# A change to a kernel

A Trainium2 kernel in raw Bass. Each change is traced through the code before it is run; then its result is given, and at the end why.

## The inputs

From the reference program:

~~~python
D_MODEL = 1024
BATCH = 1
SEQ = 512
DEPTH = 1
CHUNK = 64
EPS = 1e-6
D_MIX = D_MODEL
ATT_HEADS = 8
ATT_KV_HEADS = 2
ATT_HEAD_DIM = 64
ATT_REP = ATT_HEADS // ATT_KV_HEADS
WINDOW = 128
WIN_CHUNKS = WINDOW // CHUNK
ATT_WIDTH = ATT_HEADS * ATT_HEAD_DIM
KV_WIDTH = ATT_KV_HEADS * ATT_HEAD_DIM
SGU_WIDTH = D_MIX - ATT_WIDTH
SGU_GROUPS = 4
SGU_GROUP_DIM = SGU_WIDTH // SGU_GROUPS
SGU_LEN = 128
IN_WIDTH = ATT_WIDTH + 2 * KV_WIDTH + 2 * SGU_WIDTH
PEER_HEADS = 8
N_KEYS = 128
N_EXPERTS = N_KEYS * N_KEYS
PEER_TOPK = 16
D_KEY = 256
D_HALF = D_KEY // 2
PEER_TOKEN_BLOCK = 128
kernel_name = "hybrid_swa_sink_gmlp_peer_block"
_drawn_inputs = setup_inputs
def setup_inputs(seed: int = 0) -> dict:
    key = jax.random.key(seed)
    ks = jax.random.split(key, 20)
    D = D_MODEL
    nrm = lambda k, shape, s: jax.random.normal(k, shape, jnp.float32) * s
    gain = lambda k: 1.0 + nrm(k, (DEPTH, D), 0.05)
    return {
        "x": nrm(ks[0], (BATCH, SEQ, D), 1.0),
        "c": nrm(ks[1], (BATCH, D), 1.0),
        "w_ada": nrm(ks[2], (DEPTH, D, 6 * D), 0.5 * D ** -0.5),
        "b_ada": nrm(ks[3], (DEPTH, 6 * D), 0.01),
        "g_pre_mix": gain(ks[4]),
        "g_post_mix": gain(ks[5]),
        "g_pre_ffn": gain(ks[6]),
        "g_post_ffn": gain(ks[7]),
        "w_in": nrm(ks[8], (DEPTH, D, IN_WIDTH), D ** -0.5),
        "attn_sinks": nrm(ks[9], (DEPTH, ATT_HEADS), 1.0),
        "sgu_norm": 1.0 + nrm(ks[10], (DEPTH, SGU_WIDTH), 0.05),
        "sgu_w": nrm(ks[11], (DEPTH, SGU_GROUPS, SGU_LEN, SGU_LEN), SGU_LEN ** -0.5),
        "sgu_b": 1.0 + nrm(ks[12], (DEPTH, SGU_GROUPS, SGU_LEN), 0.1),
        "w_out": nrm(ks[13], (DEPTH, D_MIX, D), D_MIX ** -0.5),
        "peer_query": nrm(ks[14], (DEPTH, D, PEER_HEADS * D_KEY), D ** -0.5),
        "peer_keys": nrm(ks[15], (DEPTH, PEER_HEADS, 2, N_KEYS, D_HALF), D_HALF ** -0.5),
        "peer_down": nrm(ks[16], (DEPTH, N_EXPERTS, D), D ** -0.5),
        "peer_up": nrm(ks[17], (DEPTH, N_EXPERTS, D), D ** -0.5),
    }
def setup_inputs(seed=0):
    import zlib
    import numpy as np
    out = dict(_drawn_inputs(seed))
    spreads = {}
    factors = {'g_post_ffn': 4.136, 'attn_sinks': 4.288}
    for name, (base, spread) in spreads.items():
        noise = np.random.default_rng([zlib.crc32(name.encode()), seed]).standard_normal(out[name].shape)
        drawn = base * np.exp(spread * noise) if base else spread * noise
        out[name] = __import__('jax').numpy.asarray(drawn.astype(out[name].dtype))
    for name, factor in factors.items():
        out[name] = (out[name] * factor).astype(out[name].dtype)
    return out
~~~

## The kernel

This version passes the check below. Parts that the changes do not touch are left out, as marked.

~~~python
from contextlib import ExitStack
import concourse.bass as bass
from concourse import mybir
F32 = mybir.dt.float32
F32R = mybir.dt.float32r
U32 = mybir.dt.uint32
ALU = mybir.AluOpType
ACT = mybir.ActivationFunctionType
AXX = mybir.AxisListType.X
P = 128
D = 1024
T = 512
KT = D // P
NB = T // P
HEADS, KV_HEADS, HD = 8, 2, 64
CHUNK = 64
ATT = HEADS * HD
KVW = KV_HEADS * HD
SGU = D - ATT
# ... lines 20 to 25 left out
KEYS = 128
TILES = KEYS
EPS = 1e-6
LOWEST = -3.0e38
ADA_COLUMN_A = [2, 3, 0, 1]
ADA_ROW_1 = [4, 5]
ADA_COLUMN_B = [8, 9, 6, 7]
ADA_ROW_2 = [10, 11]
ADA_ORDER = ADA_COLUMN_A + ADA_ROW_1 + ADA_COLUMN_B + ADA_ROW_2
ADA_SLOTS = 3
# ... lines 36 to 42 stand in the diff
TD = GB * P
PICKS = PH * TOPK
OUTS = 2 * GB
GROUP = 2
class Chain:
    def __init__(self, eng, sem):
        self.eng, self.sem, self.base, self.n = eng, sem, 0, 0
    def mark(self, ins):
        ins.then_inc(self.sem, 1)
        self.n += 1
    def wait(self):
        self.eng.wait_ge(self.sem, self.base + self.n)
    def link(self, ins):
        self.mark(ins)
        self.wait()
    def enter(self, turn, per_turn):
        self.before, self.per_turn = self.base + self.n, per_turn
# ... lines 60 to 63 left out
class Region:
    def __init__(self, nc, start, limit):
        self.nc, self.at, self.limit = nc, start, limit
    def __call__(self, name, shape, dt=F32):
        size = 4
        for n in shape:
            size *= n
        t = self.nc.alloc_sbuf_tensor_at(name, [P] + list(shape), dt, offset=self.at)
        self.at += -(-size // 32) * 32
        assert self.at <= self.limit, (name, self.at - self.limit)
        return t
def build_block(nc, x, c, w_ada, b_ada, g_pre_mix, g_post_mix, g_pre_ffn, g_post_ffn, w_in, attn_sinks,
                sgu_norm, sgu_w, sgu_b, w_out, peer_query, peer_keys, peer_down, peer_up, out):
    ctx = ExitStack()
    with ctx:
        def sem(name):
            return ctx.enter_context(nc.semaphore(name))
        base, limit = -(-nc.sbuf_base // 32) * 32, nc.sbuf_usable_end
# ... lines 82 to 87 stand in the diff
        scale2 = kept("scale2", [KT])
        ssq = kept("ssq", [32])
        root = kept("root", [32])
        svsum = kept("svsum", [NB])
        x1 = kept("x1", [NB, D])
        gg2 = kept("gg2", [D])
# ... lines 94 to 96 left out
        ids = kept("ids", [PICKS], U32)
        gate3 = kept("gate3", [PICKS])
        h2_at = kept.at
        h2hi = kept("h2hi", [KT, T], F32R)
# ... lines 101 to 106 stand in the diff
        catT = r("catT", [KT, T])
        xn1 = Region(nc, catT_at, rest_at)("xn1", [NB, D])
        r = Region(nc, rest_at, limit)
        gg1 = r("gg1", [D])
# ... lines 111 to 116 left out
        ada = [r(f"ada{i}", [KT, 512]) for i in range(ADA_SLOTS)]
        kT = r("kT", [HTW])
        v = r("v", [NB, KVW])
        vs = r("vs", [NB, KVW])
# ... lines 121 to 134 stand in the diff
        r = Region(nc, hT_at, w_in_at)
        s_sb = [r(f"s_sb{i}", [HEADS, P]) for i in range(2)]
        pT = [r(f"pT{i}", [HEADS, P]) for i in range(2)]
        r = Region(nc, w_in_at, ada_at)
        w_out_sb = r("w_out_sb", [KT, D])
        gp1 = r("gp1", [D])
        gp2 = r("gp2", [D])
# ... lines 142 to 165 left out
        r = Region(nc, rest_at, w_in_at)
        pickT = r("pickT", [3, TD])
        onehot2 = [r(f"onehot2_{i}", [TB, KEYS]) for i in range(2)]
# ... lines 169 to 183 stand in the diff
        alo = [[r(f"alo{g}{i}", [TD], F32R) for i in range(GROUP)] for g in range(2)]
        junk = r("junk", [D])
        rows_d = [r(f"rows_d{i}", [D]) for i in range(4)]
        rows_u = [r(f"rows_u{i}", [D]) for i in range(4)]
        idx_d = [r(f"idx_d{i}", [1], U32) for i in range(4)]
        idx_u = [r(f"idx_u{i}", [1], U32) for i in range(4)]
# ... lines 190 to 195 stand in the diff
        out_v = out[0].rearrange("(b p) d -> b p d", p=P)
        ada_v = w_ada[0].rearrange("(k p) n -> p k n", p=P)
# ... lines 198 to 201 left out
        down_v = peer_down[0].rearrange("(n p) d -> n p d", p=P)
        up_v = peer_up[0].rearrange("(n p) d -> n p d", p=P)
        def row(ap):
            return ap.broadcast_to([P] + list(ap.shape[1:]))
        def one(view, n):
            return view[bass.ds(n, 1)].rearrange("o p m -> (o p) m")
        rows_in, misc_in, w_in_in, w_out_in = sem("rows_in"), sem("misc_in"), sem("w_in_in"), sem("w_out_in")
        x_in = [sem(f"x_in{i}") for i in range(NB)]
        ada_in = [sem(f"ada_in{i}") for i in range(ADA_SLOTS)]
        gp_in, keys_in = sem("gp_in"), sem("keys_in")
        wq_in = [sem(f"wq_in{i}") for i in range(2)]
        stored = [sem(f"stored{i}") for i in range(2)]
        down_in = [sem(f"down_in{i}") for i in range(2)]
        up_in = [sem(f"up_in{i}") for i in range(2)]
# ... lines 216 to 224 stand in the diff
        act_silu, act_ss, act_root, act_h1, act_z, act_sv = (
            sem(n) for n in ("act_silu", "act_ss", "act_root", "act_h1", "act_z", "act_sv"))
        act_s, act_exp, act_pt, act_o = (sem(n) for n in ("act_s", "act_exp", "act_pt", "act_o"))
        act_keys, act_h2, act_wq, act_q, act_sc, act_gexp, act_pick, act_g = (
            sem(n) for n in ("act_keys", "act_h2", "act_wq", "act_q", "act_sc", "act_gexp", "act_pick", "act_g"))
# ... lines 230 to 237 stand in the diff
            sem(n) for n in ("dve_mix", "dve_x1", "dve_xn2", "dve_htmp", "dve_h2"))
        dve_top, dve_pair, dve_sel, dve_bsub, dve_pick, dve_hot = (
            sem(n) for n in ("dve_top", "dve_pair", "dve_sel", "dve_bsub", "dve_pick", "dve_hot"))
        dve_dlo, dve_act, dve_alo, dve_y = (sem(n) for n in ("dve_dlo", "dve_act", "dve_alo", "dve_y"))
# ... lines 242 to 248 stand in the diff
            sp.dma_start(rows[ROW_C:ROW_C + KT, :], c.rearrange("o (k p) -> (o k) p", p=P)).then_inc(rows_in, 16)
            sp.dma_start(rows[ROW_B:ROW_B + 48, :], b_ada.rearrange("o (k p) -> (o k) p", p=P)).then_inc(rows_in, 16)
            sp.dma_start(rows[ROW_G1:ROW_G1 + KT, :], g_pre_mix.rearrange("o (k p) -> (o k) p", p=P)).then_inc(rows_in, 16)
            sp.dma_start(rows[ROW_G2:ROW_G2 + KT, :], g_pre_ffn.rearrange("o (k p) -> (o k) p", p=P)).then_inc(rows_in, 16)
# ... lines 253 to 259 stand in the diff
            for n in range(4):
                load_ada(n)
            for q in range(4):
                two = slice(2 * q, 2 * q + 2)
                sp.dma_start(w_in_sb[:, two, ATT:], w_in_v[:, two, ATT:]).then_inc(w_in_in, 16)
            for k in range(KT):
                for s in range(2):
# ... lines 267 to 282 stand in the diff
            for s in range(2):
                load_wq(0, s)
            with sp.Fori(1, PH) as h:
                for s in range(2):
# ... lines 287 to 313 stand in the diff
            sp.wait_ge(out_done, 16 * NB)
# ... lines 315 to 326 stand in the diff
            gp.wait_ge(zeros_ok, 2)
            gp.memset(wT[CHUNK:P, :, 0:CHUNK], 0.0).then_inc(zeros_ok, 1)
            def split_wq(h):
                for s in range(2):
                    gp.wait_ge(act_wq, 2 * h + s + 1)
                    gp.tensor_tensor(wqlo[s][:], wq[s][:], wqhi[s][:].bitcast(F32), ALU.subtract).then_inc(pool_wq, 1)
            def weigh_hits(h):
                gp.wait_ge(dve_pair, 2 * h + 2)
                for s in range(2):
                    gp.tensor_tensor(hit[s][:], hit[s][:],
                                     topf[:, s].unsqueeze(2).broadcast_to([P, NB, TOPK, TOPK]),
                                     ALU.mult).then_inc(pool_hit, 1)
            split_wq(0)
            with gp.Fori(1, PH) as h:
# ... lines 341 to 348 stand in the diff
                ch.link(gp.tensor_copy(idx[k][:], ids[:, bass.ds(n, 1)]))
                gp.nop(nofuse=True)
                return gp.indirect_dma_start(rows_[k][:], None, table[0], bass.IndirectOffsetOnAxis(ap=idx[k][:, 0:1], axis=0))
            def gather_up(n, k, first=False):
                if not first:
                    gp.wait_ge(dve_add, n - 3)
                gather(rows_u, peer_up, idx_u, n, k).then_inc(rows_u_in[k], 16)
            def turn(i, first=False, second=False):
                for k in range(4):
                    n = 4 * i + k
                    if not first:
                        gather_up(n - 4, k, first=second)
                        gp.wait_ge(dve_dot, n - 3)
                    gather(rows_d, peer_down, idx_d, n, k).then_inc(rows_d_in[k], 16)
                    gp.wait_ge(act_uhi, n + 1)
                    g, s = k // 2, k % 2
                    gp.tensor_tensor(ulo[g][s][:], up[s][:], uhi[g][s][:].bitcast(F32), ALU.subtract).then_inc(pool_ulo, 1)
# ... lines 366 to 374 left out
        def _(act):
            act.dma_start(sgw[:], sgu_w[0].rearrange("g i j -> i g j")).then_inc(misc_in, 16)
            act.dma_start(gg1[:], row(b_ada[:, 2 * D:3 * D])).then_inc(misc_in, 16)
            act.dma_start(gg2[:], row(b_ada[:, 5 * D:6 * D])).then_inc(misc_in, 16)
            act.dma_start(sgub[:].rearrange("p g i -> p (g i)"), row(sgu_b.rearrange("o g i -> o (g i)"))).then_inc(misc_in, 16)
            act.dma_start(sgun[:], row(sgu_norm)).then_inc(misc_in, 16)
            act.dma_start(sinks[:], row(attn_sinks)).then_inc(misc_in, 16)
            act.wait_ge(rows_in, 64)
            act.activation(rows[0:KT, :], rows[0:KT, :], ACT.Silu).then_inc(act_silu, 1)
            for b in range(NB):
                act.wait_ge(x_in[b], 16)
                act.activation(xn1[:, b, :], x1[:, b, :], ACT.Square, accum_out=ssq[:, b:b + 1]).then_inc(act_ss, 1)
            act.wait_ge(dve_ms, 1)
            act.activation(root[:, 0:NB], ssq[:, 0:NB], ACT.Sqrt).then_inc(act_root, 1)
            act.wait_ge(dve_mod, 1)
            act.wait_ge(zeros_ok, 3)
            for j in range(1, KT, 2):
                act.wait_ge(pe_h1, j + 1)
                act.activation(hT[:, j, CHUNK:], bank[1 + j % 4][:], ACT.Identity,
# ... lines 394 to 400 stand in the diff
                    act.activation(uT[:, m - Z_U, :], got[:], ACT.Gelu).then_inc(act_z, 1)
                elif m == Z_K:
                    act.activation(kT[:, CHUNK:], got[:], ACT.Copy).then_inc(act_z, 1)
                elif m < Z_V:
                    act.activation(qT[:, m - Z_Q, :], got[:], ACT.Copy, scale=HD ** -0.5).then_inc(act_z, 1)
                else:
                    dst = v if m == Z_V else vs
                    act.activation(dst[:].rearrange("p b n -> p (b n)"), got[:], ACT.Copy).then_inc(act_z, 1)
# ... lines 409 to 415 left out
            act.wait_ge(dve_ms, 2)
# ... lines 417 to 494 left out
            for b in range(GB):
                if b >= 2:
                    act.wait_ge(stored[b % 2], 16)
                with act.Fori(0, P // (2 * TB)) as i:
                    for u in range(2):
                        for s in range(2):
                            act.wait_ge(pe_g, b * 32 + 4 * i + 2 * u + s + 1)
                            act.activation(
# ... lines 503 to 510 stand in the diff
                    act.activation(dhi[s][:, 4 * k:4 * k + 4, :].rearrange("p k e -> p (k e)"), bank[k][:],
                                   ACT.Copy).then_inc(act_dhi, 1)
            def tile(i, g, s, first=False, second=False, last=False):
# ... lines 514 to 516 left out
                if not first and not second:
                    act.wait_ge(pe_u, OUTS * (i - 1))
# ... lines 519 to 524 stand in the diff
                act.wait_ge(dve_act, n + 1)
                act.activation(ahi[g][s][:], acts[s][:], ACT.Copy).then_inc(act_ahi, 1)
# ... lines 527 to 545 left out
            for b in range(NB):
                act.wait_ge(dve_y, OUTS * (TILES // 2)) if b < GB else act.wait_ge(dve_add, PICKS)
                act.activation(junk[:], y[:, b, :], ACT.Square, accum_out=ssq[:, 24 + b:25 + b]).then_inc(act_ss, 1)
                act.wait_ge(act_ss, NB + 3 * NB + b + 1)
            act.wait_ge(dve_ms, 3 + 2 * NB)
            act.activation(root[:, 16:20], ssq[:, 24:28], ACT.Sqrt).then_inc(act_root, 1)
        @block.vector
        def _(ve):
            ch = Chain(ve, dve)
            def mean_square(dst, src, width):
                return ve.tensor_scalar(dst, src, 1.0 / width, EPS, ALU.mult, ALU.add)
# ... lines 557 to 563 stand in the diff
            ch.link(ve.tensor_copy(wT[0:CHUNK, :, :], got[0:CHUNK]))
            ve.tensor_copy(wT[CHUNK:P, :, CHUNK:P], got[CHUNK:P, :, CHUNK:P]).then_inc(dve_wT, 1)
            ve.wait_ge(act_ss, NB)
            mean_square(ssq[:, 0:NB], ssq[:, 0:NB], D).then_inc(dve_ms, 1)
            ve.wait_ge(act_root, 1)
            ch.link(ve.reciprocal(root[:, 0:NB], root[:, 0:NB]))
            for b in range(NB):
                ve.tensor_scalar(xn1[:, b, :], x1[:, b, :], root[:, b:b + 1], None, ALU.mult).then_inc(dve_xn1, 1)
            def add_bias(first):
                ch.mark(ve.tensor_tensor(modc[:, first:first + KT], bank[0][:, first:first + KT],
                                         columns[:, ROW_B + first:ROW_B + first + KT], ALU.add))
# ... lines 575 to 581 stand in the diff
            make_scale(scale1, SC1, ROW_G1).then_inc(dve_mod, 1)
            ve.wait_ge(dve_mod, 1)
            for j in range(0, KT, 2):
# ... lines 585 to 599 stand in the diff
            def softmax_front(b):
                s = s_sb[b % 2]
# ... lines 602 to 609 left out
            def softmax_back(b):
# ... lines 611 to 615 left out
                ve.tensor_tensor(s[:], s[:], asum[:].unsqueeze(2).broadcast_to([P, HEADS, P]), ALU.mult).then_inc(dve_p, 1)
            def spatial(g):
                ve.wait_ge(pe_sgu, g + 1)
                dst = catT[:, 4 + g, :]
                ch.link(ve.tensor_tensor(dst.rearrange("p (b i) -> p b i", b=NB),
# ... lines 621 to 640 stand in the diff
            softmax_front(3)
            spatial(3)
            softmax_back(3)
            for b in range(NB):
                ve.wait_ge(act_ss, NB + 3 * b + 2)
                ch.link(ve.tensor_tensor(ssq[:, 16 + b:17 + b], ssq[:, 8 + 2 * b:9 + 2 * b], ssq[:, 9 + 2 * b:10 + 2 * b], ALU.add))
# ... lines 647 to 654 stand in the diff
                                            scalar=root[:, 8 + b:9 + b], in1=gg1[:, half],
                                            op0=ALU.mult, op1=ALU.mult).then_inc(dve_mix, 1)
                ve.wait_ge(dve_mix, 2 * b + 2)
                ve.tensor_tensor(x1[:, b, :], x1[:, b, :], xn2[:, b, :], ALU.add).then_inc(dve_x1, 1)
                ve.wait_ge(act_ss, NB + 3 * b + 3)
                mean_square(ssq[:, 20 + b:21 + b], ssq[:, 20 + b:21 + b], D).then_inc(dve_ms, 1)
# ... lines 661 to 668 stand in the diff
            ch.link(make_scale(scale2, SC2, ROW_G2))
            for j in range(KT + 1):
                if j < KT:
# ... lines 672 to 675 left out
                    ve.tensor_scalar(htmp[j % 2][:], bank[1 + j % 4][:], scale2[:, j:j + 1],
                                     modc[:, SH2 + j:SH2 + j + 1], ALU.mult, ALU.add).then_inc(dve_htmp, 1)
# ... lines 678 to 683 left out
            def top16(values, found, places):
                for half in range(2):
# ... lines 686 to 689 left out
                    ch.wait()
# ... lines 691 to 693 left out
                    if half == 0:
                        ch.wait()
# ... lines 696 to 699 left out
                        ch.wait()
# ... lines 701 to 724 left out
            def select(h):
                ve.wait_ge(pool_hit, 2 * h + 2)
                for s in range(2):
                    ve.tensor_reduce(out=pick[:, s, :, bass.ds(h, 1), :].rearrange("p b o k -> p b (o k)"),
                                     in_=hit[s][:], axis=AXX, op=ALU.add).then_inc(dve_sel, 1)
# ... lines 730 to 743 left out
            ve.tensor_tensor(pick[:, 2], best[:], bsum[:].unsqueeze(3).broadcast_to([P, NB, PH, TOPK]),
                             ALU.mult).then_inc(dve_pick, 1)
# ... lines 746 to 753 left out
            def hot_rows(m, u):
                tokens = bass.ds(m * TB, TB)
                ve.tensor_tensor(onehot2[u][:], iota[:].unsqueeze(1).broadcast_to([P, TB, KEYS]),
                                 pickT[:, 1, tokens].unsqueeze(2).broadcast_to([P, TB, KEYS]), ALU.is_equal).then_inc(dve_hot, 1)
                for k in range(TB):
                    ve.tensor_scalar(gated1[u][:, k, :], iota[:], pickT[:, 0, bass.ds(m * TB + k, 1)],
                                     pickT[:, 2, bass.ds(m * TB + k, 1)], ALU.is_equal, ALU.mult).then_inc(dve_hot, 1)
            for u in range(2):
                hot_rows(u, u)
            with ve.Fori(1, TD // (2 * TB)) as i:
# ... lines 764 to 774 stand in the diff
                    part = slice(4 * k, 4 * k + 4)
                    ve.tensor_tensor(dlo[s][:, part, :].rearrange("p k e -> p (k e)"), bank[k][:],
                                     dhi[s][:, part, :].rearrange("p k e -> p (k e)").bitcast(F32),
                                     ALU.subtract).then_inc(dve_dlo, 1)
            def add_y(i, g, q):
                ve.wait_ge(pe_u, OUTS * i + q + 1)
                part = y[:, q // 2, (q % 2) * 512:(q % 2) * 512 + 512]
                ve.tensor_tensor(part, part, bank[4 + (OUTS * g + q) % 4][:], ALU.add).then_inc(dve_y, 1)
            def dot(n, k, turn):
# ... lines 784 to 786 left out
                if turn is not None:
                    ve.wait_ge(act_g3, turn)
                ve.scalar_tensor_tensor(out=junk[:], in0=rows_d[k][:], scalar=1.0, in1=h2nat[:], op0=ALU.mult,
                                        op1=ALU.mult, accum_out=dots[:, k:k + 1]).then_inc(dve_dot, 1)
            def coefficients(i):
                ve.wait_ge(act_g3, i)
                ve.tensor_tensor(coef[:], gel3[:], gate3[:, bass.ds(4 * (i - 1), 4)], ALU.mult).then_inc(dve_coef, 1)
                ve.wait_ge(dve_coef, i)
            def add_up(n, k):
                ve.wait_ge(rows_u_in[k], 4 * (n - k) + 16)
                ve.scalar_tensor_tensor(out=y[:, GB, :], in0=rows_u[k][:], scalar=coef[:, k:k + 1], in1=y[:, GB, :],
                                        op0=ALU.mult, op1=ALU.add).then_inc(dve_add, 1)
# ... lines 799 to 805 stand in the diff
                        add_y(i - 1, 1 - g, q)
                ve.wait_ge(act_gelu, n + 1)
                ve.wait_ge(gate_in[s], 16 * i + 16)
                if not first:
                    ve.wait_ge(dve_alo, n - 1)
                ve.tensor_tensor(acts[s][:], gel[s][:], gate[s][:], ALU.mult).then_inc(dve_act, 1)
                ve.wait_ge(act_ahi, n + 1)
                ve.tensor_tensor(alo[g][s][:], acts[s][:], ahi[g][s][:].bitcast(F32), ALU.subtract).then_inc(dve_alo, 1)
                if turn is not None and k == 0:
                    coefficients(turn)
                if turn is not None:
# ... lines 817 to 822 stand in the diff
            with ve.Fori(1, TILES // 4 - 1) as i:
                for g in range(2):
# ... lines 825 to 835 left out
            mean_square(ssq[:, 24:28], ssq[:, 24:28], D).then_inc(dve_ms, 1)
            ve.wait_ge(act_root, 2 + 2 * NB + 1)
            ch.link(ve.reciprocal(root[:, 16:20], root[:, 16:20]))
            for b in range(NB):
                ch.mark(ve.scalar_tensor_tensor(out=y[:, b, :], in0=y[:, b, :], scalar=root[:, 16 + b:17 + b], in1=gg2[:],
                                                op0=ALU.mult, op1=ALU.mult))
                ch.wait()
                ve.tensor_tensor(x1[:, b, :], x1[:, b, :], y[:, b, :], ALU.add).then_inc(dve_x1, 1)
# ... lines 844 to 873 stand in the diff
                if j >= 4:
                    pe.wait_ge(act_h1 if j % 2 else dve_h1, (j - 4) // 2 + 1)
                for b in range(NB):
                    last = pe.transpose(bank[1 + j % 4][:, b * P:(b + 1) * P], xn1[:, b, j * P:(j + 1) * P], ident[:])
                last.then_inc(pe_h1, 1)
            pe.wait_ge(act_h1, 4)
            pe.wait_ge(dve_h1, 4)
# ... lines 881 to 889 stand in the diff
                                         w_in_sb[:, k, SV_AT:SV_AT + SGU], start=k == 0, stop=k == KT - 1)
                elif m < Z_V:
# ... lines 892 to 899 left out
                else:
                    at = CHUNK if m == Z_V else 0
                    for b in range(NB):
                        for k in range(KT):
# ... lines 904 to 909 stand in the diff
                for s in range(2):
                    side = slice(s * HD, (s + 1) * HD)
                    for j in range(4):
                        for q in range(2):
                            at = b * P + q * CHUNK
# ... lines 915 to 941 left out
                                     start=True, stop=True)
                last.then_inc(pe_sgu, 1)
# ... lines 944 to 966 stand in the diff
            pe.wait_ge(act_o, NB)
            pe.wait_ge(dve_sgu, GROUPS)
            for b in range(NB):
                for s in range(2):
                    if b >= 2:
                        pe.wait_ge(dve_mix, 2 * (b - 2) + s + 1)
                    for k in range(KT):
# ... lines 974 to 985 stand in the diff
                    pe.wait_ge(act_keys, m - 1)
                for k in range(4):
# ... lines 988 to 990 left out
            for j in range(KT + 1):
# ... lines 992 to 995 left out
                        last = pe.transpose(bank[1 + j % 4][:, b * P:(b + 1) * P], xn2[:, b, j * P:(j + 1) * P], ident[:])
                    last.then_inc(pe_h2, 1)
# ... lines 998 to 1005 stand in the diff
            pe.wait_ge(dve_h2, KT)
# ... lines 1007 to 1034 left out
            def gate_products(m, u, first=False):
                pe.wait_ge(dve_hot, 9 * m + 9)
                for s in range(2):
                    if not first:
                        pe.wait_ge(act_g, 2 * m + s - 3)
# ... lines 1040 to 1048 left out
            def transpose_down(n, s, first=False):
                pe.wait_ge(down_in[s], 8 * (n - s) + 16)
                for k in range(2):
                    if not first:
                        pe.wait_ge(dve_dlo, 2 * n + k - 1)
                    for q in range(4):
                        at = (4 * k + q) * P
                        last = pe.transpose(bank[k][:, q * P:(q + 1) * P], down[s][:, at:at + P], ident[:])
                    last.then_inc(pe_t, 1)
            def multiply_down(n, s, first=False):
# ... lines 1059 to 1066 left out
            def multiply_up(i, g, q, first=False):
                if q >= 4 or not first:
                    pe.wait_ge(dve_y, OUTS * i + q - 3)
                got = bank[4 + (OUTS * g + q) % 4]
                tokens, half = slice((q // 2) * P, (q // 2 + 1) * P), slice((q % 2) * 512, (q % 2) * 512 + 512)
# ... lines 1072 to 1116 left out
~~~

## The check

Each version is built for the chip and then run in the instruction-level simulator with its race detector on. The run must end, and the outputs must be finite and agree with the reference within bounds. A version can fail by a data race, a semaphore race, a deadlock, NaN or inf, wrong values, a read of memory that it has not written, or a refusal by the build. The simulator fills memory that was never written with NaN and refuses most reads of bytes that still belong to an earlier tile. The race detector takes semaphore waits and drains, with what follows from them, as order. Queue order serves between TensorE's matmuls and transposes, except in the row-tile case below; on another engine it does not order a compute instruction's write after an earlier compute instruction's read, whatever the distance. It also counts as data races, when nothing orders them, two engines on one PSUM bank and 32-partition quadrant, reads included; two matmuls from different row tiles of one tiling mode into one bank and quadrant; and two Pool instructions in which different Q7 cores both read or both write the same 16 partitions, the cores being counted from each operand's start partition. A wait on an engine's compute instruction covers its earlier compute instructions. Most reads of SBUF or PSUM bytes last written under another tensor's name are refused, padding included.

## Change 1, to the kernel above

~~~diff
--- before.py
+++ after.py
@@ -36,7 +36,8 @@
 SH1, SC1, SH2, SC2 = 0, 8, 24, 32
 ROW_C, ROW_B, ROW_G1, ROW_G2, ROWS = 0, 8, 56, 64, 72
 Z_SV, Z_U, Z_K, Z_Q, Z_V, Z_VS, Z_JOBS = 0, 4, 8, 9, 13, 14, 15
-Z_BANKS = [5, 6, 7, 1, 2, 3, 4]
+Z_BANKS = [5, 6, 1, 2, 3, 4]
+Z_ADA = 2
 HEAD_STEPS = 3 * 20 + 5
 TB = 8
 GB = NB - 1
@@ -82,6 +83,7 @@
         kept = Region(nc, base, limit)
         ident = kept("ident", [P])
         iota = kept("iota", [P])
+        ones = kept("ones", [P])
         columns = kept("columns", [ROWS])
         modc = kept("modc", [48])
         scale1 = kept("scale1", [KT])
@@ -101,6 +103,7 @@
         h2lo = kept("h2lo", [KT, T], F32R)
         rest_at = kept.at
         r = Region(nc, h2_at, rest_at)
+        qT_at = r.at
         qT = r("qT", [4, T])
         uT = r("uT", [GROUPS, T])
         catT_at = r.at
@@ -121,14 +124,17 @@
         sv = r("sv", [NB, SGU])
         wT = r("wT", [GROUPS, P])
         c_col = r("c_col", [KT])
-        c_bc = r("c_bc", [KT, P])
+        part = [r("part0", [2, 512])]
         sinks = r("sinks", [HEADS])
         amax = r("amax", [HEADS])
         asum = r("asum", [HEADS])
         asink = r("asink", [HEADS])
         rows = r("rows", [P])
+        r = Region(nc, qT_at, qT_at + 4 * T * 4)
         sgw = r("sgw", [GROUPS, P])
-        ajunk = sgw[:].rearrange("p g i -> p (g i)")
+        r = Region(nc, qT_at + 2 * T * 4, qT_at + 4 * T * 4)
+        part += [r("part1", [2, 512])]
+        ajunk = xn1[:, 0, 0:SGU]
         r = Region(nc, h2nat_at, ids_at)
         sgub = r("sgub", [GROUPS, P])
         sgun = r("sgun", [SGU])
@@ -169,15 +175,10 @@
         gated1 = [r(f"gated1_{i}", [TB, KEYS]) for i in range(2)]
         r = Region(nc, r.at, limit)
         stage = [r(f"stage{i}", [KEYS, P]) for i in range(2)]
+        stage_1_at = r.at - KEYS * P * 4
         r = Region(nc, rest_at, limit)
         y = r("y", [NB, D])
-        down = [r(f"down{i}", [D]) for i in range(2)]
-        up = [r(f"up{i}", [D]) for i in range(2)]
         gate = [r(f"gate{i}", [TD]) for i in range(2)]
-        dhi = [r(f"dhi{i}", [KT, P], F32R) for i in range(2)]
-        dlo = [r(f"dlo{i}", [KT, P], F32R) for i in range(2)]
-        uhi = [[r(f"uhi{g}{i}", [D], F32R) for i in range(GROUP)] for g in range(2)]
-        ulo = [[r(f"ulo{g}{i}", [D], F32R) for i in range(GROUP)] for g in range(2)]
         gel = [r(f"gel{i}", [TD]) for i in range(2)]
         acts = [r(f"acts{i}", [TD]) for i in range(2)]
         ahi = [[r(f"ahi{g}{i}", [TD], F32R) for i in range(GROUP)] for g in range(2)]
@@ -190,6 +191,14 @@
         dots = r("dots", [4])
         gel3 = r("gel3", [4])
         coef = r("coef", [4])
+        assert r.at <= stage_1_at
+        r = Region(nc, stage_1_at, limit)
+        down = [r(f"down{i}", [D]) for i in range(2)]
+        up = [r(f"up{i}", [D]) for i in range(2)]
+        dhi = [r(f"dhi{i}", [KT, P], F32R) for i in range(2)]
+        dlo = [r(f"dlo{i}", [KT, P], F32R) for i in range(2)]
+        uhi = [[r(f"uhi{g}{i}", [D], F32R) for i in range(GROUP)] for g in range(2)]
+        ulo = [[r(f"ulo{g}{i}", [D], F32R) for i in range(GROUP)] for g in range(2)]
         bank = [ctx.enter_context(nc.psum_tensor(f"bank{i}", [P, 512], F32)) for i in range(8)]
         gates_dram = nc.dram_tensor("gates_dram", [TILES, KEYS, TD], F32).ap()
         x_v = x[0].rearrange("(b p) d -> b p d", p=P)
@@ -216,9 +225,10 @@
         gate_in = [sem(f"gate_in{i}") for i in range(2)]
         rows_d_in = [sem(f"rows_d_in{i}") for i in range(4)]
         rows_u_in = [sem(f"rows_u_in{i}") for i in range(4)]
+        stored_part = [sem(f"stored_part{i}") for i in range(4)]
         out_done = sem("out_done")
         ident_ok, zeros_ok = sem("ident_ok"), sem("zeros_ok")
-        pe_rows, pe_wT, ada_used, pe_h1, pe_z = (sem(n) for n in ("pe_rows", "pe_wT", "ada_used", "pe_h1", "pe_z"))
+        pe_rows, pe_wT, pe_ada, pe_h1, pe_z = (sem(n) for n in ("pe_rows", "pe_wT", "pe_ada", "pe_h1", "pe_z"))
         pe_s, pe_pt, pe_o, pe_sgu, pe_mix = (sem(n) for n in ("pe_s", "pe_pt", "pe_o", "pe_sgu", "pe_mix"))
         pe_keys, pe_h2, pe_q, pe_sc, pe_pick = (sem(n) for n in ("pe_keys", "pe_h2", "pe_q", "pe_sc", "pe_pick"))
         pe_g, pe_t, pe_d, pe_u, pe_hn = (sem(n) for n in ("pe_g", "pe_t", "pe_d", "pe_u", "pe_hn"))
@@ -230,8 +240,9 @@
         act_dhi, act_uhi, act_gelu, act_ahi, act_hn, act_g3 = (
             sem(n) for n in ("act_dhi", "act_uhi", "act_gelu", "act_ahi", "act_hn", "act_g3"))
         dve = sem("dve")
-        dve_c, dve_ms, dve_xn1, dve_mod, dve_h1, dve_wT = (
-            sem(n) for n in ("dve_c", "dve_ms", "dve_xn1", "dve_mod", "dve_h1", "dve_wT"))
+        dve_ada = sem("dve_ada")
+        dve_ms, dve_xn1, dve_mod, dve_h1, dve_wT = (
+            sem(n) for n in ("dve_ms", "dve_xn1", "dve_mod", "dve_h1", "dve_wT"))
         dve_center, dve_vn, dve_sgu, dve_sub, dve_p, dve_gg = (
             sem(n) for n in ("dve_center", "dve_vn", "dve_sgu", "dve_sub", "dve_p", "dve_gg"))
         dve_mix, dve_x1, dve_xn2, dve_htmp, dve_h2 = (
@@ -242,7 +253,6 @@
         dve_ids, dve_dot, dve_coef, dve_add = (sem(n) for n in ("dve_ids", "dve_dot", "dve_coef", "dve_add"))
         pool_wq, pool_hit, pool_ulo, pool_idx, pool = (
             sem(n) for n in ("pool_wq", "pool_hit", "pool_ulo", "pool_idx", "pool"))
-        STORED = [16 * len(range(s, GB, 2)) for s in range(2)]
         block = ctx.enter_context(nc.Block())
         @block.sync
         def _(sp):
@@ -253,7 +263,7 @@
             def load_ada(n):
                 q = ADA_ORDER[n]
                 if n >= ADA_SLOTS:
-                    sp.wait_ge(ada_used, n - ADA_SLOTS + 1)
+                    sp.wait_ge(dve_ada, 2 * (n - ADA_SLOTS + 1))
                 sp.dma_start(ada[n % ADA_SLOTS][:], ada_v[:, :, q * 512:q * 512 + 512]).then_inc(ada_in[n % ADA_SLOTS], 16)
             for b in range(NB):
                 sp.dma_start(x1[:, b, :], x_v[b]).then_inc(x_in[b], 16)
@@ -267,16 +277,14 @@
                     sp.dma_start(w_in_sb[:, k, 0:ATT].rearrange("p (j s n) -> p j s n", j=4, s=2)[:, :, s, :],
                                  w_in_v[:, k, s * 256:s * 256 + 256].rearrange("p (j n) -> p j n", j=4)
                                  ).then_inc(w_in_in, 16)
-            for n in range(4, 7):
+            for n in range(4, len(ADA_ORDER)):
                 load_ada(n)
             sp.wait_ge(pe_z, Z_JOBS)
             sp.dma_start(gp1[:], row(g_post_mix)).then_inc(gp_in, 16)
             sp.dma_start(gp2[:], row(g_post_ffn)).then_inc(gp_in, 16)
             for q in range(2):
                 sp.dma_start(w_out_sb[:, 4 * q:4 * q + 4, :], w_out_v[:, 4 * q:4 * q + 4, :]).then_inc(w_out_in, 16)
-            for n in range(7, len(ADA_ORDER)):
-                load_ada(n)
-            sp.wait_ge(ada_used, len(ADA_ORDER))
+            sp.wait_ge(dve_ada, 2 * len(ADA_ORDER))
             sp.dma_start(keys[:], keys_v).then_inc(keys_in, 16)
             def load_wq(h, s):
                 sp.dma_start(wq[s][:], wq_v[:, :, bass.ds(h * 256 + s * P, P)]).then_inc(wq_in[s], 16)
@@ -287,27 +295,43 @@
                     sp.wait_ge(act_wq, 2 * h - 1 + s)
                     sp.wait_ge(pool_wq, 2 * h - 1 + s)
                     load_wq(h, s)
-            for b in range(GB):
+            def store_block(b, keys_1, signal):
+                sp.dma_start(gates_dram[keys_1, :, b * P:(b + 1) * P].rearrange("i p t -> p i t"),
+                             stage[b % 2][:, keys_1, :]).then_inc(signal, 16)
+            def load_down(n, s):
+                sp.dma_start(down[s][:], one(down_v, n)).then_inc(down_in[s], 16)
+            def load_up(n, s):
+                sp.dma_start(up[s][:], one(up_v, n)).then_inc(up_in[s], 16)
+            def load_gate(n, s):
+                sp.dma_start(gate[s][:], one(gates_dram, n)).then_inc(gate_in[s], 16)
+            for b in range(GB - 1):
                 sp.wait_ge(act_g, (b + 1) * (P // 4))
-                sp.dma_start(gates_dram[:, :, b * P:(b + 1) * P].rearrange("i p t -> p i t"),
-                             stage[b % 2][:]).then_inc(stored[b % 2], 16)
+                store_block(b, slice(0, KEYS), stored[b % 2])
+            sp.wait_ge(stored[1], 16)
             for s in range(2):
-                sp.wait_ge(stored[s], STORED[s])
-            def load_tile(n, s):
-                sp.dma_start(down[s][:], one(down_v, n)).then_inc(down_in[s], 16)
-                sp.dma_start(up[s][:], one(up_v, n)).then_inc(up_in[s], 16)
-                sp.dma_start(gate[s][:], one(gates_dram, n)).then_inc(gate_in[s], 16)
-            for s in range(2):
-                load_tile(s, s)
-            with sp.Fori(0, TILES // 2 - 1) as i:
+                load_down(s, s)
+                load_up(s, s)
+            sp.wait_ge(act_g, GB * (P // 4))
+            for q in range(4):
+                store_block(GB - 1, slice(32 * q, 32 * q + 32), stored_part[q])
+            def turn(i):
                 for s in range(2):
                     n = 2 * i + s
                     sp.wait_ge(pe_t, 2 * n + 2)
-                    sp.dma_start(down[s][:], one(down_v, n + 2)).then_inc(down_in[s], 16)
+                    load_down(n + 2, s)
                     sp.wait_ge(pool_ulo, n + 1)
-                    sp.dma_start(up[s][:], one(up_v, n + 2)).then_inc(up_in[s], 16)
+                    load_up(n + 2, s)
                     sp.wait_ge(dve_act, n + 1)
-                    sp.dma_start(gate[s][:], one(gates_dram, n + 2)).then_inc(gate_in[s], 16)
+                    load_gate(n + 2, s)
+            sp.wait_ge(stored[0], 16)
+            sp.wait_ge(stored_part[0], 16)
+            for q in range(1, 4):
+                sp.wait_ge(stored_part[q], 16)
+            for s in range(2):
+                load_gate(s, s)
+            turn(0)
+            with sp.Fori(1, TILES // 2 - 1) as i:
+                turn(i)
             for b in range(NB):
                 sp.wait_ge(dve_x1, NB + b + 1)
                 sp.dma_start(out_v[b], x1[:, b, :]).then_inc(out_done, 16)
@@ -315,12 +339,13 @@
         @block.gpsimd
         def _(gp):
             gp.memset(ident[:], 0.0).then_inc(pool, 1)
+            gp.memset(ones[:], 1.0).then_inc(ident_ok, 1)
             gp.iota(iota[:], pattern=[[1, P]], base=0, channel_multiplier=0,
                     allow_small_or_imprecise_dtypes=True).then_inc(ident_ok, 1)
             gp.wait_ge(pool, 1)
             gp.affine_select(out=ident[:], in_=ident[:], compare_op=ALU.not_equal, fill=1.0, base=0,
                              pattern=[[-1, P]], channel_multiplier=1).then_inc(ident_ok, 1)
-            gp.wait_ge(ident_ok, 2)
+            gp.wait_ge(ident_ok, 3)
             gp.memset(hT[:, :, 0:CHUNK], 0.0).then_inc(zeros_ok, 1)
             gp.wait_ge(zeros_ok, 1)
             gp.memset(kT[:, 0:CHUNK], 0.0).then_inc(zeros_ok, 1)
@@ -341,8 +366,8 @@
                 split_wq(h)
                 weigh_hits(h - 1)
             weigh_hits(PH - 1)
-            gp.wait_ge(stored[0], STORED[0])
-            gp.wait_ge(stored[1], STORED[1])
+            for q in range(4):
+                gp.wait_ge(stored_part[q], 16)
             gp.wait_ge(dve_ids, 1)
             ch = Chain(gp, pool_idx)
             def gather(rows_, table, idx, n, k):
@@ -394,7 +419,7 @@
                                bias=modc[:, SH1 + j:SH1 + j + 1], scale=scale1[:, j:j + 1]).then_inc(act_h1, 1)
             for m in range(Z_JOBS):
                 act.wait_ge(pe_z, m + 1)
-                got = bank[Z_BANKS[m % 7]]
+                got = bank[Z_BANKS[m % 6]]
                 if m < Z_U:
                     act.activation(sv[:, m, :], got[:], ACT.Gelu, accum_out=svsum[:, m:m + 1]).then_inc(act_z, 1)
                 elif m < Z_K:
@@ -503,8 +528,6 @@
                                 stage[b % 2][:, :, bass.ds(i * (2 * TB) + u * TB + 4 * s, 4)].rearrange("p i t -> p t i"),
                                 bank[1 + 2 * u + s][:].rearrange("p (t i) -> p t i", t=4),
                                 ACT.Copy).then_inc(act_g, 1)
-            for s in range(2):
-                act.wait_ge(stored[s], STORED[s])
             def down_hi(n, s):
                 for k in range(2):
                     act.wait_ge(pe_t, 2 * n + k + 1)
@@ -519,6 +542,9 @@
                 act.wait_ge(up_in[s], 16 * i + 16)
                 act.activation(uhi[g][s][:], up[s][:], ACT.Copy).then_inc(act_uhi, 1)
                 act.wait_ge(pe_d, n + 1)
+                if first and s == 0:
+                    for q in range(4):
+                        act.wait_ge(stored_part[q], 16)
                 if not first:
                     act.wait_ge(dve_act, n - 1)
                 act.activation(gel[s][:], bank[2 + s][:, 0:TD], ACT.Gelu).then_inc(act_gelu, 1)
@@ -557,7 +583,22 @@
             ve.wait_ge(pe_rows, 1)
             ch.link(ve.tensor_copy(columns[:], bank[7][:, 0:ROWS]))
             ch.link(ve.tensor_copy(c_col[:], columns[:, 0:KT]))
-            ve.tensor_copy(c_bc[:], c_col[:].unsqueeze(2).broadcast_to([P, KT, P])).then_inc(dve_c, 1)
+            def multiply_ada(n):
+                ve.wait_ge(ada_in[n % ADA_SLOTS], 16 * (n // ADA_SLOTS + 1))
+                if n >= 2:
+                    ve.wait_ge(pe_ada, n - 1)
+                a, dst = ada[n % ADA_SLOTS], part[n % 2]
+                for k in range(2):
+                    ch.mark(ve.tensor_scalar(dst[:, k, :], a[:, k, :], c_col[:, k:k + 1], None, ALU.mult))
+                for k in range(2, KT):
+                    if k % 2 == 0:
+                        ch.wait()
+                    last = ve.scalar_tensor_tensor(out=dst[:, k % 2, :], in0=a[:, k, :], scalar=c_col[:, k:k + 1],
+                                                   in1=dst[:, k % 2, :], op0=ALU.mult, op1=ALU.add)
+                    if k < KT - 2:
+                        ch.mark(last)
+                    else:
+                        last.then_inc(dve_ada, 1)
             ve.wait_ge(zeros_ok, 3)
             ve.wait_ge(pe_wT, 1)
             got = bank[6][:].rearrange("p (g i) -> p g i", g=GROUPS)
@@ -575,7 +616,9 @@
             def make_scale(dst, first, row_g):
                 return ve.scalar_tensor_tensor(out=dst[:], in0=modc[:, first:first + KT], scalar=1.0,
                                                in1=columns[:, row_g:row_g + KT], op0=ALU.add, op1=ALU.mult)
-            ve.wait_ge(ada_used, 4)
+            for n in range(4):
+                multiply_ada(n)
+            ve.wait_ge(pe_ada, 4)
             add_bias(SC1)
             add_bias(SH1)
             ch.wait()
@@ -585,15 +628,31 @@
                 ve.wait_ge(pe_h1, j + 1)
                 ve.tensor_scalar(hT[:, j, CHUNK:], bank[1 + j % 4][:], scale1[:, j:j + 1],
                                  modc[:, SH1 + j:SH1 + j + 1], ALU.mult, ALU.add).then_inc(dve_h1, 1)
+            def gate_half(n, gg, s):
+                ve.wait_ge(pe_ada, n + 1)
+                half = gg[:, s * 512:s * 512 + 512]
+                ve.tensor_tensor(half, bank[7][:], half, ALU.add).then_inc(dve_gg, 1)
+            ve.wait_ge(misc_in, 16 * 6)
+            multiply_ada(4)
+            multiply_ada(5)
+            gate_half(4, gg1, 0)
+            multiply_ada(6)
+            gate_half(5, gg1, 1)
+            multiply_ada(7)
             ve.wait_ge(act_z, Z_U)
             ch.link(ve.tensor_scalar(svsum[:], svsum[:], -1.0 / SGU, None, ALU.mult))
             for b in range(NB):
                 ve.tensor_scalar(sv[:, b, :], sv[:, b, :], svsum[:, b:b + 1], None, ALU.add).then_inc(dve_center, 1)
+            multiply_ada(8)
+            multiply_ada(9)
+            multiply_ada(10)
+            multiply_ada(11)
+            gate_half(10, gg2, 0)
+            gate_half(11, gg2, 1)
             ve.wait_ge(act_sv, NB)
             mean_square(ssq[:, 4:8], ssq[:, 4:8], SGU).then_inc(dve_ms, 1)
             ve.wait_ge(act_root, 2)
             ch.link(ve.reciprocal(root[:, 4:8], root[:, 4:8]))
-            ve.wait_ge(misc_in, 16 * 6)
             for b in range(NB):
                 ve.scalar_tensor_tensor(out=sv[:, b, :], in0=sv[:, b, :], scalar=root[:, 4 + b:5 + b], in1=sgun[:],
                                         op0=ALU.mult, op1=ALU.mult).then_inc(dve_vn, 1)
@@ -621,20 +680,16 @@
                                          bank[6][:].rearrange("p (b i) -> p b i", b=NB),
                                          sgub[:, g].unsqueeze(1).broadcast_to([P, NB, P]), ALU.add))
                 ve.tensor_tensor(dst, dst, uT[:, g, :], ALU.mult).then_inc(dve_sgu, 1)
-            def gate_half(n, gg, gp, s):
-                ve.wait_ge(ada_used, n + 1)
-                part = gg[:, s * 512:s * 512 + 512]
-                ch.link(ve.tensor_tensor(part, bank[7][:], part, ALU.add))
-                ve.wait_ge(gp_in, 32)
-                ve.tensor_tensor(part, part, gp[:, s * 512:s * 512 + 512], ALU.mult).then_inc(dve_gg, 1)
             softmax_front(0)
             spatial(0)
             softmax_back(0)
-            gate_half(4, gg1, gp1, 0)
+            ve.wait_ge(gp_in, 32)
+            for gg, gp in ((gg1, gp1), (gg2, gp2)):
+                ve.wait_ge(dve_gg, 4)
+                ch.mark(ve.tensor_tensor(gg[:], gg[:], gp[:], ALU.mult))
             softmax_front(1)
             spatial(1)
             softmax_back(1)
-            gate_half(5, gg1, gp1, 1)
             softmax_front(2)
             spatial(2)
             softmax_back(2)
@@ -647,8 +702,6 @@
                 mean_square(ssq[:, 16 + b:17 + b], ssq[:, 16 + b:17 + b], D).then_inc(dve_ms, 1)
                 ve.wait_ge(act_root, 3 + 2 * b)
                 ch.link(ve.reciprocal(root[:, 8 + b:9 + b], root[:, 8 + b:9 + b]))
-                if b == 0:
-                    ve.wait_ge(dve_gg, 2)
                 for s in range(2):
                     half = slice(s * 512, s * 512 + 512)
                     ve.scalar_tensor_tensor(out=xn2[:, b, half], in0=bank[1 + 2 * (b % 2) + s][:],
@@ -661,8 +714,6 @@
                 ve.wait_ge(act_root, 4 + 2 * b)
                 ch.link(ve.reciprocal(root[:, 12 + b:13 + b], root[:, 12 + b:13 + b]))
                 ve.tensor_scalar(xn2[:, b, :], x1[:, b, :], root[:, 12 + b:13 + b], None, ALU.mult).then_inc(dve_xn2, 1)
-            gate_half(10, gg2, gp2, 0)
-            gate_half(11, gg2, gp2, 1)
             add_bias(SC2)
             add_bias(SH2)
             ch.wait()
@@ -764,11 +815,8 @@
                 for u in range(2):
                     ve.wait_ge(pe_g, 4 * i + 2 * u - 2)
                     hot_rows(2 * i + u, u)
-            for s in range(2):
-                ve.wait_ge(stored[s], STORED[s])
-            ch.link(ve.memset(y[:], 0.0))
-            def down_lo(n, s):
-                if n is not None:
+            def down_lo(n, s, first=False):
+                if n is not None and not first:
                     ve.wait_ge(pe_d, n - 1)
                 for k in range(2):
                     ve.wait_ge(act_dhi, 2 * (0 if n is None else n) + k + 1)
@@ -799,7 +847,7 @@
                 ve.wait_ge(dve_add, n + 1)
             def tile(i, g, s, turn, first=False, last=False):
                 n, k = 2 * i + s, 2 * g + s
-                if not last:
+                if not last and not (first and s == 0):
                     down_lo(n + 1, 1 - s)
                 if not first:
                     for q in range(3 * s, 3 * s + 3):
@@ -817,6 +865,10 @@
                     add_up(n - 4, k)
                 dot(n, k, turn)
             down_lo(None, 0)
+            down_lo(1, 1, first=True)
+            for q in range(4):
+                ve.wait_ge(stored_part[q], 16)
+            ch.link(ve.memset(y[:], 0.0))
             for g in range(2):
                 for s in range(2):
                     tile(g, g, s, None, first=g == 0)
@@ -844,30 +896,28 @@
         @block.tensor
         def _(pe):
             pe.wait_ge(act_silu, 1)
-            pe.wait_ge(ident_ok, 2)
+            pe.wait_ge(ident_ok, 3)
             pe.transpose(bank[7][:, 0:ROWS], rows[0:ROWS, :], ident[0:ROWS, 0:ROWS]).then_inc(pe_rows, 1)
             pe.wait_ge(misc_in, 16 * 6)
             for g in range(GROUPS):
                 last = pe.transpose(bank[6][:, g * P:(g + 1) * P], sgw[:, g, :], ident[:])
             last.then_inc(pe_wT, 1)
-            pe.wait_ge(dve_c, 1)
-            def ada_wait(n):
-                pe.wait_ge(ada_in[n % ADA_SLOTS], 16 * (n // ADA_SLOTS + 1))
-            def ada_columns(n):
-                ada_wait(n)
-                for j in range(4):
-                    col = 4 * ADA_ORDER[n] + j
-                    for k in range(KT):
-                        last = pe.matmul(bank[0][:, col:col + 1], ada[n % ADA_SLOTS][:, k, j * P:(j + 1) * P],
-                                         c_col[:, k:k + 1], start=k == 0, stop=k == KT - 1)
-                last.then_inc(ada_used, 1)
-            def ada_row(n):
-                ada_wait(n)
-                for k in range(KT):
-                    last = pe.matmul(bank[7][:], c_bc[:, k, :], ada[n % ADA_SLOTS][:, k, :], start=k == 0, stop=k == KT - 1)
-                last.then_inc(ada_used, 1)
+            def ada_chunk(n):
+                pe.wait_ge(dve_ada, 2 * n + 2)
+                if n in (4, 5, 10, 11):
+                    if n != 4:
+                        pe.wait_ge(dve_gg, {5: 1, 10: 2, 11: 3}[n])
+                    for e in range(2):
+                        last = pe.matmul(bank[7][:], ones[:], part[n % 2][:, e, :], start=e == 0, stop=e == 1)
+                else:
+                    for j in range(4):
+                        col = 4 * ADA_ORDER[n] + j
+                        for e in range(2):
+                            last = pe.matmul(bank[0][:, col:col + 1], part[n % 2][:, e, j * P:(j + 1) * P],
+                                             ones[:, 0:1], start=e == 0, stop=e == 1)
+                last.then_inc(pe_ada, 1)
             for n in range(4):
-                ada_columns(n)
+                ada_chunk(n)
             for j in range(KT):
                 if j == 0:
                     pe.wait_ge(dve_xn1, NB)
@@ -881,9 +931,9 @@
             pe.wait_ge(dve_wT, 1)
             pe.wait_ge(w_in_in, 16 * (4 + 2 * KT))
             for m in range(Z_JOBS):
-                if m >= 7:
-                    pe.wait_ge(act_z, m - 6)
-                got = bank[Z_BANKS[m % 7]]
+                if m >= 6:
+                    pe.wait_ge(act_z, m - 5)
+                got = bank[Z_BANKS[m % 6]]
                 if m < Z_U:
                     for k in range(KT):
                         last = pe.matmul(got[:], hT[:, k, CHUNK + m * P:CHUNK + (m + 1) * P],
@@ -904,6 +954,8 @@
                             last = pe.matmul(got[:, b * P:(b + 1) * P], hT[:, k, at + b * P:at + (b + 1) * P],
                                              w_in_sb[:, k, V_AT:V_AT + KVW], start=k == 0, stop=k == KT - 1)
                 last.then_inc(pe_z, 1)
+                if 0 <= m - Z_ADA < 8:
+                    ada_chunk(4 + m - Z_ADA)
             def scores(b):
                 if b >= 1:
                     pe.wait_ge(act_s, 2 * b)
@@ -944,23 +996,18 @@
             pe.wait_ge(act_z, Z_JOBS)
             scores(0)
             mix_positions(0)
-            ada_row(4)
             scores(1)
             transpose_probs(0)
             mix_positions(1)
             attend(0)
-            pe.wait_ge(dve_gg, 1)
-            ada_row(5)
             scores(2)
             transpose_probs(1)
             mix_positions(2)
             attend(1)
-            ada_columns(6)
             scores(3)
             transpose_probs(2)
             mix_positions(3)
             attend(2)
-            ada_columns(7)
             transpose_probs(3)
             attend(3)
             pe.wait_ge(w_out_in, 32)
@@ -974,12 +1021,6 @@
                         last = pe.matmul(bank[1 + 2 * (b % 2) + s][:], catT[:, k, b * P:(b + 1) * P],
                                          w_out_sb[:, k, s * 512:s * 512 + 512], start=k == 0, stop=k == KT - 1)
                     last.then_inc(pe_mix, 1)
-                if b < 2:
-                    ada_columns(8 + b)
-            pe.wait_ge(dve_gg, 2)
-            ada_row(10)
-            pe.wait_ge(dve_gg, 3)
-            ada_row(11)
             pe.wait_ge(keys_in, 16)
             for m in range(4):
                 if m >= 2:
@@ -998,8 +1039,6 @@
                 if j >= 1:
                     k = j - 1
                     pe.wait_ge(dve_htmp, k + 1)
-                    if k == 4:
-                        pe.wait_ge(dve_gg, 4)
                     pe.transpose(bank[7 * (k // 4)][:, (k % 4) * P:(k % 4 + 1) * P], htmp[k % 2][:, GB * P:T],
                                  ident[:]).then_inc(pe_hn, 1)
             pe.wait_ge(act_h2, KT)
~~~

### Trace

1. The diff, in order.
 - `Z_BANKS` drops bank 7 (six banks), and `Z_ADA = 2` is new.
 - `ones` is a new kept tile. `c_bc` becomes `part0`, `sgw` and `part1` move onto qT bytes, and `ajunk` becomes a slice of `xn1`.
 - The expert buffers `down`, `up`, `dhi`, `dlo`, `uhi` and `ulo` move onto `stage1` bytes.
 - Semaphores: `stored_part`, `pe_ada` and `dve_ada` are new. `ada_used`, `dve_c` and `STORED` go.
 - SP: all ada loads precede the `pe_z` wait. The last gate block is stored in four parts, and `down`/`up` load before that block is finished.
 - Pool: a memset of `ones`, and `stored_part` waits. ACT: the wait on all stores moves to just before the first `gel` write.
 - DVE: `multiply_ada`, a new `gate_half`, and a later y memset. PE: `ada_chunk` inside the z jobs; the later ada products are removed.

2. Expert buffer sizes. `stage1` is 128·128·4 = 65536 bytes. `down` and `up` take 8192 each, `dhi` and `dlo` 8192 each, `uhi` and `ulo` 16384 each: 65536, an exact fit. The lower region is y 16384, gate/gel/acts 9216, ahi/alo 12288, junk 4096, rows 32768, small tiles 352, in all 75104. `stage_1_at` is rest_at + 4608 + 8192 + 8192 + 65536 = rest_at + 86528, so the assert holds. The kept region grows by 512 bytes for `ones`; the total cannot be formed, since some kept lines and the SBUF base are left out.

3. `part1` and `sgw` against qT. `part1` covers qT[2:4], written by ACT at jobs 11 and 12. Chunk 11 is issued after job 9, so `pe_z` 12 comes from a later TensorE instruction and covers its reads. `sgw` lies in qT[0], written at job 9, after `pe_wT`. `ajunk` overwrites xn1 after ACT has waited `pe_h1` 8, so the transposes are done. These overlays close.

4. `multiply_ada` arithmetic and order. The k = 0 and 1 products are marked, k = 2 waits on both, and k = 4 and k = 6 wait on the pair before. The last two add 2 to `dve_ada`. PE waits 2n+2: for n = 0, 2; n = 5, 12; n = 11, 24. Reuse of a part waits `pe_ada` n-1, which covers chunk n-2. Load n waits 2(n-2), so multiply n-3 is complete. Contraction with `ones` sums the 128 partitions, and the two e matmuls add the even and odd k halves, so the values are right.

5. Can the ada chain deadlock? Chunk 4 follows job 2. DVE has issued multiplies 4 and 5, then `gate_half(4)` waits `pe_ada` 5. Chunk 5 waits `dve_gg` 1, which that half gives. Multiply 8 follows `act_z` 4, available after job 3; chunk 8 follows job 6. Multiply 11 needs `pe_ada` 10, which is chunk 9 after job 7. Chunk 10 needs `dve_gg` 2, and chunk 11 needs the 3 that follows chunk 10. SP loads w_in before ada 4 to 11. No cycle appears.

6. PSUM in the ada part. Bank 7 no longer serves z jobs. Its halves alternate through `dve_gg`, and the removed k == 4 wait is covered by `dve_htmp`, whose DVE instruction follows `gate_half(11)`. Bank 0 columns are rewritten only after `dve_h1`, hence after the `add_bias` reads; `add_bias(SC2)` follows the `pe_ada` 12 wait.

7. Stage bytes. The last block (b = 2) uses `stage0`, while SP waits `stored[1]` before loading `down` and `up` onto `stage1`. The buffers that overlap `stage0` wait for all four parts: SP before gate, ACT before `gel`, DVE before y, Pool before rows. For SBUF this closes.

8. PSUM at the same boundary. The old SP waited every store before any `down` load, so `down_in` implied all 96 `act_g` increments. Now `sp.wait_ge(stored[1], 16)` implies only `act_g` 64. Which banks does the first transpose touch? `transpose_down(0, 0, first=True)` waits `down_in[0]` ≥ 16, skips `dve_dlo`, and writes `bank[0]` and `bank[1]`.

9. What do gate products leave in bank 1? ACT reads `bank[1 + 2 * u + s]`. There are 48 values of m. m = 46 has u = 0, so its s = 0 result is in bank 1, and its read is increment 2·46+0+1 = 93. m = 47 uses banks 3 and 4, and PE waits 2·47+0-3 = 91 and then 92. After the last gate product PE therefore knows only of `act_g` 92. Read 93 of bank 1 is not covered.

10. Does another wait cover it? `down_in[0]` carries `act_g` 64. `dve_hot` 9m+9 at m = 47 follows a DVE wait on `pe_g`, not on ACT's last reads. ACT's own order helps `multiply_down` into bank 2, since `act_dhi` comes after the `act_g` instructions on ACT, but the transpose into bank 1 precedes that. On a middle trip such as m = 20, the next bank-1 product waits for its read; only this hand-over lacks it. The PE driver lines are left out and are unchanged; no printed line waits `act_g` 93 or more on PE. The Trainium skill's PSUM page says that two engines on one bank and quadrant at once, reads included, is a collision, which hardware does not arbitrate.

11. Remaining places. `stored[0]` and `stored[1]` each reach 16 once, and each part has its own semaphore, so no mixed increments arise. `down_lo(1, 1, first=True)` only drops a wait for `pe_d` ≥ 0. `ident_ok` rises to 3, and its waits follow.

12. Forecast: the ada rework and SBUF overlays close. The early `down` load takes away the ordering between ACT's last bank 1 evacuation and TensorE's first down transpose, so a PSUM bank race is the expected report. The doubt is a PE wait among the left-out lines, and next the space total.

Verdict before the run: it fails with a data race (chance of passing: 32 in 100).

### Result

The version failed with a data race.

~~~text
PsumBankConflict: PSUM bank conflict (core 0): PE WRITE(bank1) and the earlier Activation READ(bank1) both use PSUM bank 1, partitions 0-31, and nothing orders them: the earlier instruction is Activation instruction #243 and engine PE is only synchronized with Activation instructions through #242.
Prior Instruction I-1051 : ACT Activation out=[dt.float32@stage0_132_set:R[Activation_tmp_1049][[16384, 128], [1, 4], [128, 128]]] in=[dt.float32@bank1_set:[[512, 128], [1, 512]], 0, 1, 0] func=ActivationFunctionType.Copy  update:S[act_g]++1
Current Instruction I-3621 :  PE Matmult out=[dt.float32@bank1_set:[[512, 128], [1, 128]]] in=[dt.float32@ident_49_set:[[128, 128], [1, 128]], dt.float32@down0_169_set+512:[[1024, 128], [1, 128]]] start_tensor_calc=True stop_tensor_calc=True is_transpose=True tile_size=(128, 128) tile_position=(0, 0) 
~~~

## Trying a fix

Steps 8 to 10 found this fault: Activation #243 is the bank1 read counted as `act_g` 93, and PE, synchronized through #242, knows only 92 when the transpose of `down0` writes bank1. The repair must give PE the final count, `GB * (P // 4)` = 96, before that transpose.

~~~diff
--- before.py
+++ after.py
@@ -1087,4 +1087,6 @@
                     gate_products(2 * i + u, u)
             def transpose_down(n, s, first=False):
+                if first:
+                    pe.wait_ge(act_g, GB * (P // 4))
                 pe.wait_ge(down_in[s], 8 * (n - s) + 16)
                 for k in range(2):
~~~

ACT raises `act_g` 32 times in each of three blocks, so 96 is reached and covers the last reads of banks 1 to 4. Those reads wait only on `pe_g` from gate products queued before the transpose, so no cycle forms. Nothing is allocated. The early loads onto `stage1` remain. The risk is a second fault hidden behind this one in the new expert start, such as an ordering in the left-out lines, which this run did not reach. Chance of passing: 86 in 100.

The patched version passed the check.

The run confirms that the ordering of step 10 was the missing one; the patched version was not run on a chip. The patch cures the fault and keeps the early loads. Bank 1 needs the wait only at k = 1, so the first transposes into bank 0 give up their overlap with ACT's last gate reads. The forecast's "wait only on `pe_g`" is false: for b = 2 ACT also has `act.wait_ge(stored[b % 2], 16)`. SP's store of block 0 raises it after `act_g` 32, which rests on earlier gate products and not on the transpose, so there is still no cycle. The statement that PE must have 96 before that transpose is too strong: the last read of bank 1 is `act_g` 93, and 93 would do for it.

## Why change 1 failed

Before the change, SP waited for both `STORED` counts ahead of any `down` load, so `down_in` carried every gate read by ACT to PE. The deciding rule comes from the check and from the Trainium skill's PSUM page: a TensorE write and a ScalarE read on one bank and quadrant need ordering. By that page a collision raises `PSUM_COLLISION` and the reader mostly gets wrong data. The transpose could also overwrite unread gates, if ACT lags.

The trace in hindsight. Steps 8 to 10 decided it, and they hold. Step 7 is wrong in one detail: by the sizes in step 2, `y` and `gate` end at rest_at + 19456, `gel[0]` ends at rest_at + 20992, and `stage0` starts there, so these buffers lie on the bytes of `pickT`, `onehot2` and `gated1`, not of `stage0`. This does not touch the verdict.

Step 10 rested partly on unprinted PE driver lines. The result settles that doubt for this pair: no hidden PE wait covers the read. Step 2's open space total is also settled, since the program was built and simulated. Step 12 named no second fault, and the patched version, which differs from the failing one only by the added wait, showed none. Its pass also supports the overlays and the ada chain of steps 3 to 7 in the simulator; it settles nothing about a chip.

To carry over. When a load is moved ahead of a store wait, list every order that its completion semaphore carried to other engines, including PSUM bank reuse. At the hand-over between phases, compare, bank by bank, the last access's increment with the value that the new writer is sure of, through its own waits and what follows from them.
